# A change to a kernel

A Trainium2 kernel in raw Bass. Each change is traced through the code before it is run; then its result is given, and at the end why.

## The inputs

From the reference program:

~~~python
D_MODEL = 1024
BATCH = 1
SEQ = 512
DEPTH = 1
DEC_BATCH = 8
DEC_SEQ = 1
PAST_LEN = 4096
PAGE_SIZE = 128
MIX_WIDTH = D_MODEL
POOL_WIDTH = MIX_WIDTH // 2
POOL_WINDOWS = (2, 4, 8, 16)
POOL_GROUPS = len(POOL_WINDOWS)
POOL_GROUP_DIM = POOL_WIDTH // POOL_GROUPS
POOL_BUF = max(POOL_WINDOWS) - 1
SSD_WIDTH = MIX_WIDTH - POOL_WIDTH
SSD_HEAD_DIM = 64
SSD_HEADS = SSD_WIDTH // SSD_HEAD_DIM
SSD_GROUPS = 2
SSD_STATE = 64
SSD_CONV = 4
SSD_CHUNK = 128
SSD_BC = SSD_GROUPS * SSD_STATE
CONV_DIM = SSD_WIDTH + 2 * SSD_BC
IN_DIM = POOL_WIDTH + SSD_WIDTH + CONV_DIM + SSD_HEADS
N_EXPERT_GROUPS = 4
EXPERTS_PER_GROUP = 8
EXPERT_TOP_K = 2
EXPERT_FF = 256
PLE_DIM = 256
EPS = 1e-6
kernel_name = 'hybrid_pool_ssd_hmoe_step'
~~~

The reference program's inputs, by name, type and shape:

~~~text
x_prompt: float32 [1, 512, 1024]
x_sample: float32 [8, 1, 1024]
p_prompt: float32 [1, 1, 512, 256]
p_sample: float32 [1, 8, 1, 256]
state_pool: float32 [1, 8, 15, 512]
state_conv: float32 [1, 8, 3, 768]
state_ssm: float32 [1, 8, 8, 64, 64]
norm_mix: float32 [1, 1024]
w_in: float32 [1, 1024, 1800]
pool_lin_w: float32 [1, 4, 128, 128]
pool_lin_b: float32 [1, 4, 128]
pool_scale: float32 [1, 512]
conv_w: float32 [1, 4, 768]
conv_b: float32 [1, 768]
dt_bias: float32 [1, 8]
a_log: float32 [1, 8]
d_skip: float32 [1, 8]
ssd_norm: float32 [1, 512]
w_out: float32 [1, 1024, 1024]
norm_ffn: float32 [1, 1024]
router_grp_w: float32 [1, 1024, 4]
router_grp_b: float32 [1, 4]
router_exp_w: float32 [1, 1024, 32]
router_exp_b: float32 [1, 32]
exp_w_gate: float32 [1, 4, 8, 1024, 256]
exp_w_up: float32 [1, 4, 8, 1024, 256]
exp_w_down: float32 [1, 4, 8, 256, 1024]
norm_ple: float32 [1, 1024]
ple_gate_w: float32 [1, 1024, 1024]
ple_gate_b: float32 [1, 1024]
ple_proj_w: float32 [1, 256, 1024]
norm_final: float32 [1024]
~~~

## The kernel

This version passes the check below. Parts that the changes do not touch are left out, as marked.

~~~python
import concourse.bass as bass
from concourse import mybir
from contextlib import ExitStack
F32 = mybir.dt.float32
BF16 = mybir.dt.bfloat16
I32 = mybir.dt.int32
U32 = mybir.dt.uint32
ALU = mybir.AluOpType
ACT = mybir.ActivationFunctionType
AX = mybir.AxisListType
P = 128
D = 1024
KT = D // P
SEQ, NS = 512, 8
TOK = SEQ + NS
HALF = TOK // 2
NT = 5
ROWS = [128, 128, 128, 128, NS]
PW, NG, WINS, BUF = 512, 4, (2, 4, 8, 16), 15
NH, HD, NST = 8, 64, 64
XT = 6
CONV = XT * P
TAPS = 4
NC_ = SEQ // P
IN_DIM = 1800
NE, FF, PLE = 32, 256, 256
S = 64
EXTRA = 2 * TOK // S
NB = NE + EXTRA
U = 4
NBT = NB + U
NONE = 1 << 20
EPS = 1e-6
GU = KT * 2 * FF
DN = 2 * D
V_MIX, V_PB, V_PS, V_CW, V_CB, V_SN, V_FFN, V_PLE, NV = 0, 8, 12, 16, 40, 46, 50, 58, 66
C_ID, C_CAUSAL, C_BEFORE, C_ONES, C_I2, C_INV, C_POOLSEL, C_IOTA, C_TOKID, C_BAD, C_INVW, C_EPS = (
    0, 128, 256, 384, 512, 576, 640, 672, 704, 709, 714, 718)
NCONST = 719
H_EXP, H_ROW, NHEAD = 0, 512, 1536
# ... lines 41 to 66 left out
def build(nc, a, o):
    ctx = ExitStack()
    with ctx:
        def sem(name):
            return ctx.enter_context(nc.semaphore(name))
        class Steps:
            def __init__(self, eng, own):
                self.eng, self.own, self.n = eng, own, 0
            def __call__(self, ins):
                self.n += 1
                ins.then_inc(self.own, 1)
                self.eng.wait_ge(self.own, self.n)
        top = [0]
        def region(n):
            start = top[0]
            top[0] += (n + 7) // 8 * 8
            return start
# ... lines 84 to 86 left out
        R_dn = region(2 * DN)
        R_aT = region(KT * TOK)
        R_v = region(NG * (SEQ + BUF))
        R_xc = region(XT * TOK)
# ... lines 91 to 94 left out
        R_g = region(2 * D)
# ... lines 96 to 99 left out
        mem = ctx.enter_context(nc.sbuf_tensor("mem", [P, top[0]], F32))
        def at(off, *shape, rows=P):
            n = 1
            for s in shape:
                n *= s
            view = mem[0:rows, off:off + n]
            if len(shape) == 2:
                view = view.rearrange("p (a b) -> p a b", b=shape[1])
            if len(shape) == 3:
                view = view.rearrange("p (a b c) -> p a b c", b=shape[1], c=shape[2])
            return view
        const = at(R_const, NCONST)
# ... lines 112 to 114 left out
        h1 = at(R_x, NT, D)
# ... lines 116 to 127 left out
        junk = at(R_g, D)
# ... lines 129 to 135 left out
        H = at(R_gu, NC_, 512)
        xdtE = at(R_gu + 2048, NC_, 512)
        eE = at(R_gu + 4096, 4, SEQ)
        rsg = at(R_gu + 4096, 2, TOK)
        y = at(R_gu + 6144, 4, SEQ)
        dtw = [at(R_dn + i * TOK, TOK, rows=NH) for i in range(6)]
        M = at(R_dn, NH, SEQ)
        BC = at(R_dn + 2048, 4, 512)
        zeros = at(R_dn + 3584, 512)
        dt = at(R_dt, TOK, rows=NH)
        acs = at(R_dt + TOK, TOK, rows=NH)
        xtok = at(R_g, NC_, 512)
        Btok = at(R_act, NC_, P)
        seg = at(R_row, 2, SEQ)
        Gm = at(R_row + 1024, 2, SEQ)
        hs = at(R_samp, 4, NS * NST)
        stmp = at(R_samp + 2048, 2, NS * NST)
        win = [at(R_xbc + i * 528, 528) for i in range(2)]
        pp = at(R_xbc, NT, D)
        w_pp = at(R_v, 2, D)
        pT = at(R_xc, 2, TOK)
        prow = at(R_xc + 2 * TOK, NT, PLE)
        w_ple = at(R_aT, KT, D)
        bfin = at(R_samp + 1024, D)
        bple = at(R_samp + 2048, D)
        uTr = at(R_tb, 2, KT * P)
        uT = at(R_tb, 2, KT * S)
        G = at(R_g, 2, D, rows=S)
        sg = mem[S:2 * S, R_act:R_act + 2 * FF].rearrange("p (a b) -> p a b", b=FF)
        act_tok = mem[S:2 * S, R_g:R_g + 2 * FF].rearrange("p (a b) -> p a b", b=FF)
        actT = at(R_aT + KT * D, 2, 2 * S)
        ysb = at(R_row, 2, D, rows=S)
        Yg = at(R_gu, 2 * NT, D)
        yout = at(R_gu + 2 * NT * D, NT, D)
        sm = [R_small]
        def small(*shape, rows=P):
            r = at(sm[0], *shape, rows=rows)
            n = 1
            for s in shape:
                n *= s
            sm[0] += n
            assert sm[0] <= R_small + 1136
            return r
# ... lines 179 to 183 left out
        RL = small(NC_, NH)
# ... lines 185 to 198 left out
        idle = small(8)
        wgt = small(NT, 2)
        ro = [R_samp]
        def rout(*shape, base=ro):
            r = at(base[0], *shape)
            n = 1
            for s in shape:
                n *= s
            base[0] += n
            return r
        L = rout(NT, 36)
# ... lines 210 to 223 left out
        rr = rout(NT, 2)
        ovt = rout(NT, 2)
# ... lines 226 to 234 left out
        oh = rout(NT, 2 * NE, base=ro2)
        tmp = rout(NT, 2 * NE, base=ro2)
        assert ro2[0] <= R_dt + 2 * TOK
        vecrow = ctx.enter_context(nc.sbuf_tensor("vecrow", [NV, P], F32))
        slot_i = ctx.enter_context(nc.sbuf_tensor("slot_i", [P, NT, 2], I32))
        int_w = ctx.enter_context(nc.sbuf_tensor("int_w", [P, NE], I32))
        tok_i = ctx.enter_context(nc.sbuf_tensor("tok_i", [P, NT], I32))
        out_i = ctx.enter_context(nc.sbuf_tensor("out_i", [P, NT, 2], I32))
        idx_all = ctx.enter_context(nc.sbuf_tensor("idx_all", [S, NBT], I32))
        idx_i = [ctx.enter_context(nc.sbuf_tensor(f"idx_i{q}", [S, 1], I32)) for q in range(2)]
        btab = ctx.enter_context(nc.sbuf_tensor("btab", [1, NB + 8], I32))
        nloop = ctx.enter_context(nc.sbuf_tensor("nloop", [1, 2], I32))
        PS = [ctx.enter_context(nc.psum_tensor(f"PS{i}", [P, 512], F32)) for i in range(8)]
        u_dram = nc.dram_tensor("u_rows", (TOK, D), F32).ap()
        slots_dram = nc.dram_tensor("slot_tokens", (NBT * S, 1), I32).ap()
        y_dram = nc.dram_tensor("block_rows", (NB * S, D), F32).ap()
        COLS = [("xbc", m, 2 * PW + m * P, P) for m in range(XT)] + [("dt", 0, IN_DIM - NH, NH)]
        COLS += [("z", m, PW + m * P, P) for m in range(4)] + [("v", m, m * P, P) for m in range(NG)]
        ld_bias = sem("ld_bias")
        ld_const = sem("ld_const")
        ld_head = sem("ld_head")
        ld_hs = sem("ld_hs")
# ... lines 257 to 263 left out
        ld_wple = sem("ld_wple")
# ... lines 265 to 274 left out
        s_Y_done = sem("s_Y_done")
# ... lines 276 to 312 left out
        s_g_init = sem("s_g_init")
        s_gated = sem("s_gated")
# ... lines 315 to 317 left out
        s_h9_ready = sem("s_h9_ready")
        s_idle = sem("s_idle")
        s_idx = sem("s_idx")
        s_inproj_done = sem("s_inproj_done")
        s_inproj_out = sem("s_inproj_out")
        s_lg_done = sem("s_lg_done")
        s_lg_out = sem("s_lg_out")
        s_loop_out = sem("s_loop_out")
        s_m_ready = sem("s_m_ready")
        s_mixP_ready = sem("s_mixP_ready")
        s_mix_ready = sem("s_mix_ready")
        s_oh_ready = sem("s_oh_ready")
        s_outp_done = sem("s_outp_done")
        s_outp_out = sem("s_outp_out")
        s_pT_done = sem("s_pT_done")
        s_pT_out = sem("s_pT_out")
        s_pads = sem("s_pads")
        s_pool_done = sem("s_pool_done")
        s_pp_done = sem("s_pp_done")
        s_pp_out = sem("s_pp_out")
        s_r_rstd = sem("s_r_rstd")
# ... lines 339 to 355 left out
        s_u_ready = sem("s_u_ready")
        s_up_done = sem("s_up_done")
        s_vec_T = sem("s_vec_T")
        s_vst_T = sem("s_vst_T")
        s_vst_out = sem("s_vst_out")
        s_vst_ready = sem("s_vst_ready")
        s_xT_done = sem("s_xT_done")
        s_xdtE_ready = sem("s_xdtE_ready")
        s_xn_ready = sem("s_xn_ready")
        s_ysb_free = sem("s_ysb_free")
        slots_filled = sem("slots_filled")
        st_conv = sem("st_conv")
        st_fin = sem("st_fin")
        st_hs = sem("st_hs")
        st_out = sem("st_out")
        st_pool = sem("st_pool")
        st_shift = sem("st_shift")
        st_slots = sem("st_slots")
        st_zeros = sem("st_zeros")
        ld_x = [sem(f"ld_x{i}") for i in range(NT)]
        ld_w = [sem(f"ld_w{i}") for i in range(3)]
        w_full = [sem(f"w_full{i}") for i in range(U)]
        d_full = [sem(f"d_full{i}") for i in range(2)]
        idx_full = sem("idx_full")
        g_full = [sem(f"g_full{i}") for i in range(2)]
        y_written = [sem(f"y_written{i}") for i in range(2)]
        u_stored = [sem(f"u_stored{i}") for i in range(2)]
        yg_full = [sem(f"yg_full{i}") for i in range(NT)]
        block = ctx.enter_context(nc.Block())
        @block.sync
        def _(sp):
            sp.dma_start(const, a["consts"]).then_inc(ld_const, 16)
            for t in range(NT):
                src = a["x_prompt"][0, t * P:(t + 1) * P, :] if t < 4 else a["x_sample"][:, 0, :]
                sp.dma_start(h1[0:ROWS[t], t, :], src).then_inc(ld_x[t], 16)
            w = a["w_in"][0].rearrange("(k p) n -> p k n", p=P)
            for i, (lo, hi) in enumerate([(2 * PW, IN_DIM), (PW, 2 * PW), (0, PW)]):
# ... lines 393 to 408 left out
            sp.wait_ge(s_samp_done, 1)
            for t in range(4):
                sp.dma_start(o["ssm_s"][0, :, 2 * t:2 * t + 2].rearrange("b h p n -> (h p) b n"),
                             hs[:, t].rearrange("p (b n) -> p b n", n=NST)).then_inc(st_hs, 16)
            sp.wait_ge(s_fin_out, 1)
            sp.dma_start(o["ssm_p"][0, 0].rearrange("(t h) p n -> (h p) t n", h=2), fin).then_inc(st_fin, 16)
            sp.wait_ge(s_gated, 4)
            sp.wait_ge(s_mixP_ready, NG)
            sp.dma_start(w_pp, a["ple_proj_w"][0].rearrange("(k p) n -> p k n", p=P)).then_inc(ld_p, 16)
            sp.dma_start(prow[:, 0:4, :], a["p_prompt"][0, 0].rearrange("(t p) n -> p t n", p=P)).then_inc(ld_p, 16)
            sp.dma_start(prow[0:NS, 4, :], a["p_sample"][0, :, 0, :]).then_inc(ld_p, 16)
            def load_gate_up(slot, src_e):
                sp.dma_start(gu[slot][:, 0:KT, :], a["exp_w_gate"][src_e].rearrange("a (k p) f -> p (a k) f", p=P)
                             ).then_inc(w_full[slot], 16)
                sp.dma_start(gu[slot][:, KT:2 * KT, :], a["exp_w_up"][src_e].rearrange("a (k p) f -> p (a k) f", p=P)
                             ).then_inc(w_full[slot], 16)
            def load_down(slot, src_e):
                sp.dma_start(dn[slot], a["exp_w_down"][src_e].rearrange("a (k p) n -> p (a k) n", p=P)
                             ).then_inc(d_full[slot], 16)
            sp.wait_ge(st_fin, 16)
            sp.wait_ge(s_mix_ready, 4)
            for b in range(2):
                load_gate_up(b, bass.ds(b, 1))
                load_down(b, bass.ds(b, 1))
            for t in range(NT):
                sp.wait_ge(s_u_ready, t + 1)
                rows = ROWS[t]
                sp.dma_start(u_dram[t * P:t * P + rows, :], row[0:rows, t % 2, :]).then_inc(u_stored[t % 2], 16)
            sp.wait_ge(st_hs, 64)
            sp.dma_start(bfin, a["norm_final"].unsqueeze(0).to_broadcast((P, D))).then_inc(ld_bias, 16)
            sp.dma_start(bple, a["ple_gate_b"].to_broadcast((P, D))).then_inc(ld_bias, 16)
            sp.wait_ge(s_outp_done, NT)
            for b in range(2, U):
                load_gate_up(b, bass.ds(b, 1))
            sp.wait_ge(s_rt_ready, 1)
            m = sp.value_load(nloop[0:1, 1:2], min_val=NE // U - 1, max_val=NB // U - 1)
            sp.wait_ge(s_pp_out, 2 * NT)
            sp.dma_start(w_ple, a["ple_gate_w"][0].rearrange("(k p) n -> p k n", p=P)).then_inc(ld_wple, 16)
            with sp.Fori(0, m) as i:
                for s in range(U):
                    e = sp.value_load(btab[0:1, bass.ds(i * U + (U + s), 1)], min_val=0, max_val=NE - 1)
                    sp.wait_ge(s_up_done, i * U + (s + 1))
                    load_gate_up(s, bass.ds(e, 1))
                    e = sp.value_load(btab[0:1, bass.ds(i * U + (s + 2), 1)], min_val=0, max_val=NE - 1)
                    sp.wait_ge(s_Y_ready, i * U + (s + 1))
                    load_down(s % 2, bass.ds(e, 1))
            for s in range(2):
                e = sp.value_load(btab[0:1, bass.ds(m * U + (s + 2), 1)], min_val=0, max_val=NE - 1)
                sp.wait_ge(s_Y_ready, m * U + (s + 1))
                load_down(s % 2, bass.ds(e, 1))
            for t in range(NT):
                rows = ROWS[t]
                sp.wait_ge(s_f_y, t + 1)
                dst = o["y_p"][0, t * P:(t + 1) * P, :] if t < 4 else o["y_s"][:, 0, :]
                sp.dma_start(dst, yout[0:rows, t, :]).then_inc(st_out, 16)
            sp.wait_ge(st_out, 16 * NT)
            sp.wait_ge(st_shift, 32)
# ... lines 466 to 469 left out
        def _(pe):
            def transpose(dst, src, n):
                return pe.transpose(dst, src, ident[0:n, 0:n])
# ... lines 473 to 482 left out
            for j in range(2 * NT):
                t, half = j // 2, j % 2
                R = ROWS[t]
# ... lines 486 to 492 left out
            def inproj(j):
                kind, m, col, n = COLS[j]
                pe.wait_ge(ld_w[0 if j <= XT else 1 if kind == "z" else 2], 16)
                if j >= 2:
                    pe.wait_ge(s_inproj_out, j - 1)
                for k in range(KT):
                    for h in range(2):
                        ins = pe.matmul(PS[2 * (j % 2) + h][0:n, 0:HALF], w_in[:, k, col:col + n],
                                        aT[:, k, h * HALF:(h + 1) * HALF], start=(k == 0), stop=(k == KT - 1))
                ins.then_inc(s_inproj_done, 1)
# ... lines 503 to 554 left out
            def head_row(h):
                pe.wait_ge(s_scan1_out, 17)
                if h >= 4:
                    pe.wait_ge(s_R_out, h - 3)
                pe.matmul(PS[4 + h % 4][:, :], headc[:, H_ROW + h * P:H_ROW + (h + 1) * P], acs[:, 0:SEQ],
                          start=True, stop=True).then_inc(s_R_done, 1)
# ... lines 561 to 573 left out
            for h in range(NH):
# ... lines 575 to 579 left out
                if h % 2:
                    ins.then_inc(s_Y_done, 1)
            for t in range(4):
                rows = slice(64 * (t // 2), 64 * (t // 2) + 64)
# ... lines 584 to 601 left out
            for g in range(NG):
# ... lines 603 to 607 left out
                if g >= 1:
                    pe.wait_ge(s_mixP_ready, g)
                for h in range(2):
                    ins = pe.matmul(PS[6 + h][:, 0:HALF], w_lin[:, g, :], mixT[:, g, h * HALF:(h + 1) * HALF],
# ... lines 612 to 620 left out
            def outproj(t):
                R = ROWS[t]
                if t == 0:
                    pe.wait_ge(ld_wout, 16)
                    pe.wait_ge(s_mixP_ready, NG)
                    pe.wait_ge(s_mix_ready, 4)
                if t >= 2:
# ... lines 628 to 633 left out
            def u_rows(t):
                R = ROWS[t]
# ... lines 636 to 647 left out
            def route(t):
                R = ROWS[t]
                pe.wait_ge(s_uTr_out, 2 * t + 2)
                pe.wait_ge(ld_rt, 64)
                for k in range(KT):
                    ins = pe.matmul(PS[6][0:R, t * 36:(t + 1) * 36], uTr[:, t % 2, k * P:k * P + R],
                                    w_rt[:, k, :], start=(k == 0), stop=(k == KT - 1))
                ins.then_inc(s_lg_done, 1)
# ... lines 656 to 668 left out
            for t in range(NT):
                R = ROWS[t]
                if t >= 1:
                    pe.wait_ge(s_pT_out, t)
                for q in range(2):
                    ins = transpose(PS[7][:, q * P:q * P + R], prow[0:R, t, q * P:(q + 1) * P], R)
                ins.then_inc(s_pT_done, 1)
                if t == 1:
                    route(3)
                    u_rows(4)
            route(4)
            def pleproj(t):
                R = ROWS[t]
                for h in range(2):
# ... lines 683 to 686 left out
                    if j >= 4:
                        pe.wait_ge(s_pp_out, j - 3)
                    for q in range(2):
                        ins = pe.matmul(PS[j % 4][0:R, :], pT[:, q, t * P:t * P + R], w_pp[:, q, h * 512:(h + 1) * 512],
                                        start=(q == 0), stop=(q == 1))
                    ins.then_inc(s_pp_done, 1)
            pleproj(0)
            pe.wait_ge(s_oh_ready, 1)
# ... lines 695 to 706 left out
            pe.wait_ge(g_full[0], 16)
            def block_rows(b2):
                for k in range(KT):
                    ins = transpose(PS[6 + b2][:, k * S:(k + 1) * S], G[:, b2, k * P:(k + 1) * P], S)
                ins.then_inc(s_T_done, 1)
            block_rows(0)
            pe.wait_ge(s_pp_out, 2 * NT)
            with pe.Fori(0, n) as i:
                for s in range(U):
# ... lines 716 to 725 left out
                    pe.wait_ge(s_act_ready, i * U + (s + 1))
                    pe.wait_ge(s_ysb_free, i * U + (s + 1))
                    for f in range(2):
                        ins = pe.matmul(PS[2][:, f * S:(f + 1) * S], act_tok[:, s % 2, f * P:(f + 1) * P], ident[S:2 * S, S:2 * S],
# ... lines 730 to 738 left out
            def v_rows(t):
                R = ROWS[t]
                pe.wait_ge(s_f_v, t + 1)
                for half in range(2):
                    if t >= 1:
                        pe.wait_ge(s_f_vT, 2 * t - 1 + half)
                    for q in range(4):
                        k = 4 * half + q
                        ins = transpose(PS[6 + half][:, q * P:q * P + R], row[0:R, t % 2, k * P:(k + 1) * P], R)
                    ins.then_inc(s_f_T, 1)
            def gates(t):
                R = ROWS[t]
                pe.wait_ge(s_f_vT, 2 * t + 2)
                if t == 0:
                    pe.wait_ge(ld_wple, 16)
                if t >= 2:
                    pe.wait_ge(s_f_gb, 2 * t - 2)
                for h in range(2):
                    for k in range(KT):
                        ins = pe.matmul(PS[2 * (t % 2) + h][0:R, :], uTr[:, t % 2, k * P:k * P + R],
                                        w_ple[:, k, h * 512:(h + 1) * 512], start=(k == 0), stop=(k == KT - 1))
                    ins.then_inc(s_f_g, 1)
# ... lines 761 to 766 left out
        def _(act):
            step = Steps(act, own_act)
            A = act.activation
# ... lines 770 to 789 left out
            act.dma_start(w_rt[:, :, 4:36], a["router_exp_w"][0].rearrange("(k p) n -> p k n", p=P)).then_inc(ld_rt, 16)
            act.dma_start(rbias[:, 0:4], a["router_grp_b"].to_broadcast((P, 4))).then_inc(ld_rt, 16)
            act.dma_start(rbias[:, 4:36], a["router_exp_b"].to_broadcast((P, NE))).then_inc(ld_rt, 16)
            def rms(t, src, j, squares, ready):
                R = ROWS[t]
                step(A(squares[0:R, :], src, ACT.Square, accum_out=ss[0:R, j:j + 1]))
                A(rms_[0:R, j:j + 1], ss[0:R, j:j + 1], ACT.Sqrt, bias=eps[0:R, :], scale=1.0 / D).then_inc(ready, 1)
# ... lines 797 to 801 left out
            A(xcs[:, :, :, 0:3], PS[7][:, 0:144].rearrange("p (m b k) -> p m b k", b=NS, k=3), ACT.Copy)
            A(vsum, PS[7][:, 256:256 + NG * NS].rearrange("p (g b) -> p g b", b=NS), ACT.Copy).then_inc(s_states_in, 1)
            def out(j):
                kind, m, _, n = COLS[j]
# ... lines 806 to 822 left out
            def conv_silu(m):
                act.wait_ge(s_conv_pre, m + 1)
                A(xc[:, m, 0:SEQ], xc[:, m, 0:SEQ], ACT.Silu).then_inc(s_conv_out, 1)
# ... lines 826 to 848 left out
            def seg_exp(h):
                act.wait_ge(s_R_out, h + 1)
                A(seg[:, h % 2, :], seg[:, h % 2, :], ACT.Exp).then_inc(s_seg_exp, 1)
# ... lines 852 to 867 left out
            for t in range(4):
                act.wait_ge(s_gated, t + 1)
                A(zs[:, t, 0:SEQ], y[:, t, :], ACT.Square)
                A(zs[:, t, SEQ:TOK], ys[:, t, :], ACT.Square).then_inc(s_sq_out, 1)
# ... lines 872 to 875 left out
                      bias=eps, scale=1.0 / (2 * P)).then_inc(s_gn_ln, 1)
            act.wait_ge(s_gn_ln, 4)
            for g in range(2):
                A(rsg[:, g, :], rsg[:, g, :], ACT.Exp, scale=-0.5).then_inc(s_gn_out, 1)
            for t in range(NT):
                act.wait_ge(s_outp_out, t + 1)
                rms(t, h1[0:ROWS[t], t, :], 5 + t, junk, s_r_rstd)
            for t in range(NT):
                R = ROWS[t]
                act.wait_ge(s_pT_done, t + 1)
                A(pT[:, :, t * P:t * P + R], PS[7][:, 0:2 * P].rearrange("p (q c) -> p q c", c=P)[:, :, 0:R],
                  ACT.Copy).then_inc(s_pT_out, 1)
            def pp_out(j):
                R = ROWS[j // 2]
                act.wait_ge(s_pp_done, j + 1)
                A(pp[0:R, j // 2, (j % 2) * 512:(j % 2 + 1) * 512], PS[j % 4][0:R, :], ACT.Copy).then_inc(s_pp_out, 1)
            pp_out(0)
            pp_out(1)
# ... lines 894 to 900 left out
            with act.Fori(0, n) as i:
                for s in range(U):
                    act.wait_ge(s_up_done, i * U + (s + 1))
                    A(sg[:, s % 2, :], PS[0][0:S, 0:FF], ACT.Silu).then_inc(s_sg_ready, 1)
                    act.wait_ge(s_Y_ready, i * U + (s + 1))
                    act.wait_ge(y_written[s % 2], i * 32 + 16 * (s // 2 + 1))
                    A(ysb[:, s % 2, 0:512], PS[4][0:S, :], ACT.Copy)
                    A(ysb[:, s % 2, 512:1024], PS[5][S:2 * S, :], ACT.Copy).then_inc(s_ysb_free, 1)
                    act.wait_ge(s_ysb_free, i * U + (s + 2))
                    act.dma_start(y_dram[bass.ds(i * (U * S) + s * S, S), :], ysb[:, s % 2, :]).then_inc(y_written[s % 2], 16)
            def norm_h2(t):
                act.wait_ge(s_f_h2, t + 1)
                rms(t, h1[0:ROWS[t], t, :], 10 + t, yout[:, t, :], s_f_rstd)
            def final(t):
                R = ROWS[t]
                act.wait_ge(s_f_gb, 2 * t + 2)
                A(Yg[0:R, 2 * t, :], Yg[0:R, 2 * t, :], ACT.Sigmoid).then_inc(s_f_sig, 1)
                act.wait_ge(s_f_h3, t + 1)
                rms(t, h1[0:R, t, :], 15 + t, yout[:, t, :], s_f_r2)
# ... lines 920 to 925 left out
        @block.gpsimd
        def _(pool):
            step = Steps(pool, own_pool)
            step(pool.memset(idle[:, :], 0.0))
            pool.memset(xbc[:, :, 0:TAPS - 1], 0.0)
            pool.memset(v[:, :, 0:BUF], 0.0).then_inc(s_pads, 1)
            step(pool.memset(zeros, 0.0))
            step(pool.memset(int_w[:, :], NONE))
            pool.dma_start(slots_dram.rearrange("(p s) a -> p (s a)", s=NBT * S // P), int_w[:, 0:NBT * S // P]
                           ).then_inc(st_slots, 16)
            pool.wait_ge(s_inproj_out, XT)
            pool.dma_start(y_dram[NE * S:NB * S, :].rearrange("(p r) (h n) -> p (r h) n", p=P, n=512),
                           zeros.unsqueeze(1).to_broadcast((P, EXTRA * S * 2 // P, 512))).then_inc(st_zeros, 16)
            pool.tensor_copy(cst[:, :, 0:3], xbc[:, :, SEQ:SEQ + 3])
            pool.tensor_copy(cst[:, :, 3:11], xcs[:, :, :, 3]).then_inc(s_cst_ready, 1)
            pool.wait_ge(s_scan1_out, 17)
            pool.wait_ge(ld_hs, 64)
            def bn(view):
                return view.rearrange("p (b n) -> p b n", n=NST)
# ... lines 945 to 961 left out
            for g in range(NG):
# ... lines 963 to 975 left out
                pool.tensor_tensor(mixT[:, g, 0:SEQ], mixT[:, g, 0:SEQ], v[:, g, BUF:BUF + SEQ], ALU.subtract).then_inc(s_m_ready, 1)
            pool.wait_ge(s_m_ready, NG)
            pool.wait_ge(s_rt_ready, 1)
            pool.wait_ge(st_slots, 16)
            for t in range(NT):
                R = ROWS[t]
                for k in range(2):
                    pool.indirect_dma_start(slots_dram, bass.IndirectOffsetOnAxis(ap=slot_i[0:R, t, k:k + 1], axis=0),
                                            tok_i[0:R, t:t + 1], None).then_inc(slots_filled, 16)
            pool.wait_ge(slots_filled, 16 * 2 * NT)
            pool.dma_start(idx_all[:, :], slots_dram.rearrange("(s b) a -> s (b a)", b=NBT)).then_inc(idx_full, 16)
            n = pool.value_load(nloop[0:1, 0:1], min_val=NE // U, max_val=NB // U)
            pool.wait_ge(u_stored[0], 48)
            pool.wait_ge(u_stored[1], 32)
            pool.wait_ge(s_g_init, 1)
            pool.wait_ge(idx_full, 16)
            for q in range(2):
                pool.memset(idle[:, 5 + q:6 + q], 0.0).then_inc(y_written[q], 16)
            def idle_step(before):
                pool.wait_ge(s_idle, before)
                pool.tensor_tensor(idle[:, 0:1], idle[:, 1:2], idle[:, 2:3], ALU.add).then_inc(s_idle, 1)
            pool.tensor_tensor(idle[:, 0:1], idle[:, 1:2], idle[:, 2:3], ALU.add).then_inc(s_idle, 1)
            def gather(q):
                pool.indirect_dma_start(G[:, q, :], None, u_dram, bass.IndirectOffsetOnAxis(ap=idx_i[q][:, 0:1], axis=0),
                                        bounds_check=TOK - 1, oob_is_err=False).then_inc(g_full[q], 16)
            for q in range(2):
                pool.tensor_copy(idx_i[q][:, :], idx_all[:, q:q + 1]).then_inc(s_idx, 1)
            pool.wait_ge(s_idx, 2)
            for q in range(2):
                gather(q)
            with pool.Fori(0, n) as i:
                for s in range(U):
                    pool.wait_ge(s_T_done, i * U + (s + 1))
                    pool.wait_ge(g_full[s % 2], i * 32 + 16 * (s // 2 + 1))
                    idle_step(i * 3 * U + (3 * s + 1))
                    pool.tensor_copy(idx_i[s % 2][:, :], idx_all[:, bass.ds(i * U + (s + 2), 1)]).then_inc(s_idle, 1)
                    idle_step(i * 3 * U + (3 * s + 3))
                    gather(s % 2)
            pool.wait_ge(y_written[0], n * 32 + 16)
            pool.wait_ge(y_written[1], n * 32 + 16)
            pool.wait_ge(s_idle, n * 3 * U + 1)
            pool.tensor_tensor(idle[:, 0:1], idle[:, 1:2], idle[:, 2:3], ALU.add).then_inc(s_loop_out, 1)
            pool.wait_ge(s_loop_out, 1)
            for t in range(NT):
                R = ROWS[t]
                for k in range(2):
                    pool.indirect_dma_start(Yg[0:R, 2 * t + k, :], None, y_dram,
                                            bass.IndirectOffsetOnAxis(ap=out_i[0:R, t, k:k + 1], axis=0)
                                            ).then_inc(yg_full[t], 16)
        @block.vector
        def _(dve):
            step = Steps(dve, own_dve)
            tt, ts, stt = dve.tensor_tensor, dve.tensor_scalar, dve.scalar_tensor_tensor
            def last(ins, signal, count):
                ins.then_inc(signal, 1)
                dve.wait_ge(signal, count)
            def tiles(bank, n=4):
                return bank.rearrange("p (c l) -> p c l", l=bank.shape[1] // n)
            def gains(col, k, n, m):
                return vec[:, col + k:col + k + n].unsqueeze(2).to_broadcast((P, n, m))
            dve.wait_ge(s_vec_T, 1)
            step(dve.tensor_copy(vec, PS[6][:, 0:NV]))
            def norm_x(t):
                R = ROWS[t]
                dve.wait_ge(s_rstd_x, t + 1)
                step(dve.reciprocal(rstd[0:R, t:t + 1], rms_[0:R, t:t + 1]))
                if t >= 2:
                    dve.wait_ge(s_xT_done, 2 * (t - 1))
                ts(row[0:R, t % 2, :], h1[0:R, t, :], rstd[0:R, t:t + 1], None, ALU.mult).then_inc(s_xn_ready, 1)
            def take_x(j):
                t, half = j // 2, j % 2
                R = ROWS[t]
                dve.wait_ge(s_xT_done, j + 1)
                tt(aT[:, 4 * half:4 * half + 4, t * P:t * P + R], tiles(PS[4 + j % 2][:, :])[:, :, 0:R],
                   gains(V_MIX, 4 * half, 4, R), ALU.mult).then_inc(s_aT_taken, 1)
# ... lines 1051 to 1075 left out
            dve.wait_ge(s_inproj_out, XT + 1)
            stt(neg, raw, -1.0, raw, ALU.mult, ALU.min).then_inc(s_dt_neg, 1)
            dve.wait_ge(s_dt_exp, 1)
            last(ts(u, e, 1.0, None, ALU.add), s_dt_u, 1)
# ... lines 1080 to 1094 left out
            for kind in range(2):
                tt(stmp[:, kind, :].rearrange("p (b n) -> p b n", n=NST),
                   xc[:, 4 + kind, SEQ:TOK].unsqueeze(2).to_broadcast((P, NS, NST)), i2, ALU.mult).then_inc(s_diag_ready, 1)
            dve.wait_ge(s_cst_ready, 1)
            for t in range(4):
# ... lines 1100 to 1113 left out
                dve.wait_ge(s_scan1_done, 9 + c)
                dve.tensor_copy(xtok[:, c, :], PS[4 + c][:, :]).then_inc(s_scan1_out, 1)
            dve.wait_ge(s_scan1_done, 13)
            dve.tensor_copy(dx, PS[4][:, 0:4 * (NS + 1)].rearrange("p (t b) -> p t b", b=NS + 1)).then_inc(s_scan1_out, 1)
            for q in range(4):
                dve.wait_ge(s_scan1_done, 14 + q)
                if q == 3:
                    dve.wait_ge(st_zeros, 16)
                dve.tensor_copy(BC[:, q, :], PS[5 + q % 3][:, :]).then_inc(s_scan1_out, 1)
            dve.wait_ge(s_scan1_out, 17)
            def head_seg(h):
                dve.wait_ge(s_R_done, h + 1)
                bank = PS[4 + h % 4]
                dve.tensor_copy(RL[:, :, h], tiles(bank[:, :])[:, :, P - 1])
                for c in range(NC_):
                    cc = slice(c * P, (c + 1) * P)
                    ins = ts(seg[:, h % 2, cc], bank[:, cc], acsT[:, c, h:h + 1], 0.0, ALU.subtract, ALU.min)
                ins.then_inc(s_R_out, 1)
            def head_scores(h):
                dve.wait_ge(s_seg_exp, h + 1)
                if h == 4:
                    dve.wait_ge(s_samp_done, 1)
                last(tt(M[:, h, :], seg[:, h % 2, :], Gm[:, h // 4, :], ALU.mult), s_M_ready, h + 1)
# ... lines 1137 to 1145 left out
            for c in range(NC_):
                tt(xdtE[:, c, :].rearrange("p (h q) -> p h q", q=HD), xtok[:, c, :].rearrange("p (h q) -> p h q", q=HD),
                   te[:, c, :].unsqueeze(2).to_broadcast((P, NH, HD)), ALU.mult).then_inc(s_xdtE_ready, 1)
            dve.wait_ge(s_S_done, 1)
            last(dve.tensor_copy(H[:, 0, :], PS[4][:, :]), s_S_out, 1)
# ... lines 1151 to 1156 left out
            for t in range(4):
                D_col = dx[:, t, NS:NS + 1]
                dve.wait_ge(s_Y_done, t + 1)
                step(stt(y[:, t, :], xc[:, t, 0:SEQ], D_col, PS[t][:, :], ALU.mult, ALU.add))
                dve.wait_ge(s_YO_done, t + 1)
# ... lines 1162 to 1167 left out
            for g in range(NG):
                dve.wait_ge(s_pool_done, g + 1)
                for h in range(2):
                    ins = ts(mixT[:, g, h * HALF:(h + 1) * HALF], PS[6 + h][:, 0:HALF], vec[:, V_PB + g:V_PB + g + 1],
                             vec[:, V_PS + g:V_PS + g + 1], ALU.add, ALU.mult)
                ins.then_inc(s_mixP_ready, 1)
            for t in range(4):
                dve.wait_ge(s_gn_out, t // 2 + 1)
                wn = vec[:, V_SN + t:V_SN + t + 1]
                stt(mixT[:, 4 + t, 0:SEQ], y[:, t, :], wn, rsg[:, t // 2, 0:SEQ], ALU.mult, ALU.mult)
                stt(mixT[:, 4 + t, SEQ:TOK], ys[:, t, :], wn, rsg[:, t // 2, SEQ:TOK], ALU.mult, ALU.mult).then_inc(s_mix_ready, 1)
            def residual(t):
                R = ROWS[t]
                dve.wait_ge(s_outp_done, t + 1)
                for h in range(2):
                    hh = slice(h * 512, (h + 1) * 512)
                    ins = tt(h1[0:R, t, hh], PS[2 * (t % 2) + h][0:R, :], h1[0:R, t, hh], ALU.add)
                ins.then_inc(s_outp_out, 1)
            def norm_u(t):
                R = ROWS[t]
                dve.wait_ge(s_r_rstd, t + 1)
                step(dve.reciprocal(rstd[0:R, 5 + t:6 + t], rms_[0:R, 5 + t:6 + t]))
                if t < 2:
                    dve.wait_ge(st_pool, 32)
                else:
                    dve.wait_ge(u_stored[t % 2], 16 * (t // 2))
                    dve.wait_ge(s_uTr_done, 2 * (t - 1))
                ts(row[0:R, t % 2, :], h1[0:R, t, :], rstd[0:R, 5 + t:6 + t], None, ALU.mult).then_inc(s_u_ready, 1)
            def take_rows(bank, t, half, gain_col, signal):
                R = ROWS[t]
                tt(uTr[:, t % 2, :].rearrange("p (k c) -> p k c", c=P)[:, 4 * half:4 * half + 4, 0:R],
                   tiles(bank[:, :])[:, :, 0:R], gains(gain_col, 4 * half, 4, R), ALU.mult).then_inc(signal, 1)
            def take_u(t):
                if t >= 2:
                    dve.wait_ge(s_lg_done, t - 1)
                for half in range(2):
                    dve.wait_ge(s_uTr_done, 2 * t + half + 1)
                    take_rows(PS[4 + half], t, half, V_FFN, s_uTr_out)
            def take_logits(t):
                R = ROWS[t]
                dve.wait_ge(s_lg_done, t + 1)
                last(tt(L[0:R, t, :], PS[6][0:R, t * 36:(t + 1) * 36], rbias[0:R, :], ALU.add), s_lg_out, t + 1)
# ... lines 1210 to 1282 left out
            step(stt(rr, rq, -float(S), rk, ALU.mult, ALU.add))
            step(ts(cmp0, rq, 0.5, None, ALU.is_gt))
            step(tt(ovt, ovt, rq, ALU.add))
            step(stt(ovt, ovt, float(NE - 1), eid, ALU.add, ALU.subtract))
            step(tt(ovt, ovt, cmp0, ALU.mult))
            step(tt(ovt, ovt, eid, ALU.add))
            step(stt(cmp0, rr, float(NBT), ovt, ALU.mult, ALU.add))
            step(dve.tensor_copy(si, cmp0))
            step(stt(rr, ovt, float(S), rr, ALU.mult, ALU.add))
            step(dve.tensor_copy(out_i[:, :, :], rr))
            step(dve.tensor_copy(tok_i[:, :], const[:, C_TOKID:C_TOKID + NT]))
            t16 = tmp[0:1, :, :].rearrange("p t e -> p (t e)")
            for j in range(0, EXTRA, 8):
                tj = t16[:, 0:8 * NE].rearrange("p (j e) -> p j e", e=NE)
                step(tt(tj, ove[0:1, :].unsqueeze(1).to_broadcast((1, 8, NE)),
                        iota[0:1, j:j + 8].unsqueeze(2).to_broadcast((1, 8, NE)), ALU.is_le))
                step(dve.tensor_reduce(rk.rearrange("p t k -> p (t k)")[0:1, 0:8], tj, AX.X, ALU.add))
                step(ts(btab[:, NE + j:NE + j + 8], rk.rearrange("p t k -> p (t k)")[0:1, 0:8], float(NE - 1), None, ALU.min))
            step(dve.tensor_copy(btab[:, 0:NE], iota[0:1, :]))
            step(ts(rk[0:1, 0, :], ove[0:1, NE - 1:NE].to_broadcast((1, 2)), float(NE + U - 1), None, ALU.add))
            step(dve.tensor_copy(nloop[:, :], rk[0:1, 0, :]))
            step(ts(nloop[:, :], nloop[:, :], 2, None, ALU.arith_shift_right))
            ts(nloop[:, 1:2], nloop[:, 1:2], -1, None, ALU.add).then_inc(s_rt_ready, 1)
            dve.memset(G, 0.0).then_inc(s_g_init, 1)
            dve.memset(idle[:, 4:5], 0.0).then_inc(s_ysb_free, 1)
            def take_block(b2):
                tt(uT[:, b2, :].rearrange("p (k c) -> p k c", c=S), PS[6 + b2][:, :].rearrange("p (k c) -> p k c", c=S),
                   gains(V_FFN, 0, KT, S), ALU.mult).then_inc(s_uT_ready, 1)
            n = dve.value_load(nloop[0:1, 0:1], min_val=NE // U, max_val=NB // U)
            dve.wait_ge(s_T_done, 1)
            take_block(0)
            dve.wait_ge(s_pp_out, 2 * NT)
            with dve.Fori(0, n) as i:
                for s in range(U):
# ... lines 1317 to 1319 left out
                    dve.wait_ge(s_actT_done, i * U + (s + 1))
                    dve.tensor_copy(actT[:, s % 2, :], PS[2][:, 0:2 * S]).then_inc(s_actT_ready, 1)
                    dve.wait_ge(s_T_done, i * U + (s + 2))
                    take_block((s + 1) % 2)
            def combine(t):
                R = ROWS[t]
                dve.wait_ge(yg_full[t], 32)
                step(stt(h1[0:R, t, :], Yg[0:R, 2 * t, :], wgt[0:R, t, 0:1], h1[0:R, t, :], ALU.mult, ALU.add))
                stt(h1[0:R, t, :], Yg[0:R, 2 * t + 1, :], wgt[0:R, t, 1:2], h1[0:R, t, :], ALU.mult, ALU.add).then_inc(s_f_h2, 1)
                dve.wait_ge(s_f_rstd, t + 1)
                step(dve.reciprocal(rstd[0:R, 10 + t:11 + t], rms_[0:R, 10 + t:11 + t]))
                if t >= 2:
                    dve.wait_ge(s_f_T, 2 * (t - 1))
                ts(row[0:R, t % 2, :], h1[0:R, t, :], rstd[0:R, 10 + t:11 + t], None, ALU.mult).then_inc(s_f_v, 1)
            def take_v(t):
                if t >= 2:
                    dve.wait_ge(s_f_g, 2 * (t - 1))
                for half in range(2):
                    dve.wait_ge(s_f_T, 2 * t + half + 1)
                    take_rows(PS[6 + half], t, half, V_PLE, s_f_vT)
            def finish(t):
                R = ROWS[t]
# ... lines 1342 to 1350 left out
                step(dve.reciprocal(rstd[0:R, 15 + t:16 + t], rms_[0:R, 15 + t:16 + t]))
                stt(yout[0:R, t, :], h1[0:R, t, :], rstd[0:R, 15 + t:16 + t], bfin[0:R, :], ALU.mult, ALU.mult).then_inc(s_f_y, 1)
            dve.wait_ge(ld_bias, 32)
            combine(0)
# ... lines 1355 to 1362 left out
_INS = ["x_prompt", "x_sample", "p_prompt", "p_sample", "state_pool", "state_conv", "state_ssm", "norm_mix",
# ... lines 1364 to 1366 left out
_OUTS = [("y_p", (1, SEQ, D)), ("y_s", (NS, 1, D)), ("pool_p", (1, 1, BUF, PW)), ("conv_p", (1, 1, TAPS - 1, CONV)),
         ("ssm_p", (1, 1, NH, HD, NST)), ("pool_s", (1, NS, BUF, PW)), ("conv_s", (1, NS, TAPS - 1, CONV)),
         ("ssm_s", (1, NS, NH, HD, NST))]
def kernel(**inputs):
# ... lines 1371 to 1379 left out
    a = {k[3:]: nc.dram_tensor(k, v.shape, F32, kind="ExternalInput").ap() for k, v in arrays.items()}
    o = {name: nc.dram_tensor(f"out_{name}", shape, F32, kind="ExternalOutput").ap() for name, shape in _OUTS}
# ... lines 1382 to 1385 left out
~~~

## The check

Each version is built for the chip and then run in the instruction-level simulator with its race detector on. The run must end, and the outputs must be finite and agree with the reference within bounds. A version can fail by a data race, a semaphore race, a deadlock, NaN or inf, wrong values, a read of memory that it has not written, or a refusal by the build. The simulator fills memory that was never written with NaN and refuses most reads of bytes that still belong to an earlier tile.

## Change 1, to the kernel above

~~~diff
--- before.py
+++ after.py
@@ -141,7 +141,6 @@
         dtw = [at(R_dn + i * TOK, TOK, rows=NH) for i in range(6)]
         M = at(R_dn, NH, SEQ)
         BC = at(R_dn + 2048, 4, 512)
-        zeros = at(R_dn + 3584, 512)
         dt = at(R_dt, TOK, rows=NH)
         acs = at(R_dt + TOK, TOK, rows=NH)
         xtok = at(R_g, NC_, 512)
@@ -152,9 +151,9 @@
         stmp = at(R_samp + 2048, 2, NS * NST)
         win = [at(R_xbc + i * 528, 528) for i in range(2)]
         pp = at(R_xbc, NT, D)
-        w_pp = at(R_v, 2, D)
-        pT = at(R_xc, 2, TOK)
-        prow = at(R_xc + 2 * TOK, NT, PLE)
+        w_pp = at(R_g, 2, D)
+        pT = at(R_aT + KT * D, 2, TOK)
+        prow = at(R_dn + DN, NT, PLE)
         w_ple = at(R_aT, KT, D)
         bfin = at(R_samp + 1024, D)
         bple = at(R_samp + 2048, D)
@@ -238,16 +237,17 @@
         vecrow = ctx.enter_context(nc.sbuf_tensor("vecrow", [NV, P], F32))
         slot_i = ctx.enter_context(nc.sbuf_tensor("slot_i", [P, NT, 2], I32))
         int_w = ctx.enter_context(nc.sbuf_tensor("int_w", [P, NE], I32))
-        tok_i = ctx.enter_context(nc.sbuf_tensor("tok_i", [P, NT], I32))
-        out_i = ctx.enter_context(nc.sbuf_tensor("out_i", [P, NT, 2], I32))
+        tok_i = ctx.enter_context(nc.sbuf_tensor("tok_i", [P, NT, 2], I32))
+        out_all = ctx.enter_context(nc.sbuf_tensor("out_all", [S, NBT], I32))
         idx_all = ctx.enter_context(nc.sbuf_tensor("idx_all", [S, NBT], I32))
+        out_i = [ctx.enter_context(nc.sbuf_tensor(f"out_i{q}", [S, 1], I32)) for q in range(2)]
         idx_i = [ctx.enter_context(nc.sbuf_tensor(f"idx_i{q}", [S, 1], I32)) for q in range(2)]
         btab = ctx.enter_context(nc.sbuf_tensor("btab", [1, NB + 8], I32))
         nloop = ctx.enter_context(nc.sbuf_tensor("nloop", [1, 2], I32))
         PS = [ctx.enter_context(nc.psum_tensor(f"PS{i}", [P, 512], F32)) for i in range(8)]
         u_dram = nc.dram_tensor("u_rows", (TOK, D), F32).ap()
         slots_dram = nc.dram_tensor("slot_tokens", (NBT * S, 1), I32).ap()
-        y_dram = nc.dram_tensor("block_rows", (NB * S, D), F32).ap()
+        y_dram = nc.dram_tensor("choice_rows", (2 * TOK, D), F32).ap()
         COLS = [("xbc", m, 2 * PW + m * P, P) for m in range(XT)] + [("dt", 0, IN_DIM - NH, NH)]
         COLS += [("z", m, PW + m * P, P) for m in range(4)] + [("v", m, m * P, P) for m in range(NG)]
         ld_bias = sem("ld_bias")
@@ -322,7 +322,6 @@
         s_inproj_out = sem("s_inproj_out")
         s_lg_done = sem("s_lg_done")
         s_lg_out = sem("s_lg_out")
-        s_loop_out = sem("s_loop_out")
         s_m_ready = sem("s_m_ready")
         s_mixP_ready = sem("s_mixP_ready")
         s_mix_ready = sem("s_mix_ready")
@@ -359,6 +358,7 @@
         s_vst_T = sem("s_vst_T")
         s_vst_out = sem("s_vst_out")
         s_vst_ready = sem("s_vst_ready")
+        s_y_out = sem("s_y_out")
         s_xT_done = sem("s_xT_done")
         s_xdtE_ready = sem("s_xdtE_ready")
         s_xn_ready = sem("s_xn_ready")
@@ -371,7 +371,6 @@
         st_pool = sem("st_pool")
         st_shift = sem("st_shift")
         st_slots = sem("st_slots")
-        st_zeros = sem("st_zeros")
         ld_x = [sem(f"ld_x{i}") for i in range(NT)]
         ld_w = [sem(f"ld_w{i}") for i in range(3)]
         w_full = [sem(f"w_full{i}") for i in range(U)]
@@ -412,8 +411,7 @@
                              hs[:, t].rearrange("p (b n) -> p b n", n=NST)).then_inc(st_hs, 16)
             sp.wait_ge(s_fin_out, 1)
             sp.dma_start(o["ssm_p"][0, 0].rearrange("(t h) p n -> (h p) t n", h=2), fin).then_inc(st_fin, 16)
-            sp.wait_ge(s_gated, 4)
-            sp.wait_ge(s_mixP_ready, NG)
+            sp.wait_ge(s_Y_done, 4)
             sp.dma_start(w_pp, a["ple_proj_w"][0].rearrange("(k p) n -> p k n", p=P)).then_inc(ld_p, 16)
             sp.dma_start(prow[:, 0:4, :], a["p_prompt"][0, 0].rearrange("(t p) n -> p t n", p=P)).then_inc(ld_p, 16)
             sp.dma_start(prow[0:NS, 4, :], a["p_sample"][0, :, 0, :]).then_inc(ld_p, 16)
@@ -429,7 +427,7 @@
             sp.wait_ge(s_mix_ready, 4)
             for b in range(2):
                 load_gate_up(b, bass.ds(b, 1))
-                load_down(b, bass.ds(b, 1))
+            load_down(0, bass.ds(0, 1))
             for t in range(NT):
                 sp.wait_ge(s_u_ready, t + 1)
                 rows = ROWS[t]
@@ -440,10 +438,11 @@
             sp.wait_ge(s_outp_done, NT)
             for b in range(2, U):
                 load_gate_up(b, bass.ds(b, 1))
+            sp.dma_start(w_ple, a["ple_gate_w"][0].rearrange("(k p) n -> p k n", p=P)).then_inc(ld_wple, 16)
+            sp.wait_ge(s_pT_done, NT)
+            load_down(1, bass.ds(1, 1))
             sp.wait_ge(s_rt_ready, 1)
             m = sp.value_load(nloop[0:1, 1:2], min_val=NE // U - 1, max_val=NB // U - 1)
-            sp.wait_ge(s_pp_out, 2 * NT)
-            sp.dma_start(w_ple, a["ple_gate_w"][0].rearrange("(k p) n -> p k n", p=P)).then_inc(ld_wple, 16)
             with sp.Fori(0, m) as i:
                 for s in range(U):
                     e = sp.value_load(btab[0:1, bass.ds(i * U + (U + s), 1)], min_val=0, max_val=NE - 1)
@@ -456,6 +455,12 @@
                 e = sp.value_load(btab[0:1, bass.ds(m * U + (s + 2), 1)], min_val=0, max_val=NE - 1)
                 sp.wait_ge(s_Y_ready, m * U + (s + 1))
                 load_down(s % 2, bass.ds(e, 1))
+            sp.wait_ge(y_written[0], m * 32 + 48)
+            sp.wait_ge(y_written[1], m * 32 + 48)
+            for t in range(NT):
+                sp.dma_start(Yg[0:ROWS[t], 2 * t:2 * t + 2, :],
+                             y_dram[2 * t * P:2 * (t * P + ROWS[t]), :].rearrange("(p k) n -> p k n", k=2)
+                             ).then_inc(yg_full[t], 16)
             for t in range(NT):
                 rows = ROWS[t]
                 sp.wait_ge(s_f_y, t + 1)
@@ -879,7 +884,7 @@
                 A(rsg[:, g, :], rsg[:, g, :], ACT.Exp, scale=-0.5).then_inc(s_gn_out, 1)
             for t in range(NT):
                 act.wait_ge(s_outp_out, t + 1)
-                rms(t, h1[0:ROWS[t], t, :], 5 + t, junk, s_r_rstd)
+                rms(t, h1[0:ROWS[t], t, :], 5 + t, pp[:, NT - 1, :], s_r_rstd)
             for t in range(NT):
                 R = ROWS[t]
                 act.wait_ge(s_pT_done, t + 1)
@@ -906,8 +911,6 @@
                     act.wait_ge(y_written[s % 2], i * 32 + 16 * (s // 2 + 1))
                     A(ysb[:, s % 2, 0:512], PS[4][0:S, :], ACT.Copy)
                     A(ysb[:, s % 2, 512:1024], PS[5][S:2 * S, :], ACT.Copy).then_inc(s_ysb_free, 1)
-                    act.wait_ge(s_ysb_free, i * U + (s + 2))
-                    act.dma_start(y_dram[bass.ds(i * (U * S) + s * S, S), :], ysb[:, s % 2, :]).then_inc(y_written[s % 2], 16)
             def norm_h2(t):
                 act.wait_ge(s_f_h2, t + 1)
                 rms(t, h1[0:ROWS[t], t, :], 10 + t, yout[:, t, :], s_f_rstd)
@@ -929,13 +932,10 @@
             step(pool.memset(idle[:, :], 0.0))
             pool.memset(xbc[:, :, 0:TAPS - 1], 0.0)
             pool.memset(v[:, :, 0:BUF], 0.0).then_inc(s_pads, 1)
-            step(pool.memset(zeros, 0.0))
             step(pool.memset(int_w[:, :], NONE))
             pool.dma_start(slots_dram.rearrange("(p s) a -> p (s a)", s=NBT * S // P), int_w[:, 0:NBT * S // P]
                            ).then_inc(st_slots, 16)
             pool.wait_ge(s_inproj_out, XT)
-            pool.dma_start(y_dram[NE * S:NB * S, :].rearrange("(p r) (h n) -> p (r h) n", p=P, n=512),
-                           zeros.unsqueeze(1).to_broadcast((P, EXTRA * S * 2 // P, 512))).then_inc(st_zeros, 16)
             pool.tensor_copy(cst[:, :, 0:3], xbc[:, :, SEQ:SEQ + 3])
             pool.tensor_copy(cst[:, :, 3:11], xcs[:, :, :, 3]).then_inc(s_cst_ready, 1)
             pool.wait_ge(s_scan1_out, 17)
@@ -981,13 +981,13 @@
                 R = ROWS[t]
                 for k in range(2):
                     pool.indirect_dma_start(slots_dram, bass.IndirectOffsetOnAxis(ap=slot_i[0:R, t, k:k + 1], axis=0),
-                                            tok_i[0:R, t:t + 1], None).then_inc(slots_filled, 16)
+                                            tok_i[0:R, t, k:k + 1], None).then_inc(slots_filled, 16)
             pool.wait_ge(slots_filled, 16 * 2 * NT)
-            pool.dma_start(idx_all[:, :], slots_dram.rearrange("(s b) a -> s (b a)", b=NBT)).then_inc(idx_full, 16)
+            pool.dma_start(out_all[:, :], slots_dram.rearrange("(s b) a -> s (b a)", b=NBT)).then_inc(idx_full, 16)
             n = pool.value_load(nloop[0:1, 0:1], min_val=NE // U, max_val=NB // U)
             pool.wait_ge(u_stored[0], 48)
             pool.wait_ge(u_stored[1], 32)
-            pool.wait_ge(s_g_init, 1)
+            pool.wait_ge(s_g_init, 2)
             pool.wait_ge(idx_full, 16)
             for q in range(2):
                 pool.memset(idle[:, 5 + q:6 + q], 0.0).then_inc(y_written[q], 16)
@@ -1007,21 +1007,17 @@
                 for s in range(U):
                     pool.wait_ge(s_T_done, i * U + (s + 1))
                     pool.wait_ge(g_full[s % 2], i * 32 + 16 * (s // 2 + 1))
-                    idle_step(i * 3 * U + (3 * s + 1))
+                    pool.wait_ge(y_written[s % 2], i * 32 + 16 * (s // 2 + 1))
+                    idle_step(i * 4 * U + (4 * s + 1))
                     pool.tensor_copy(idx_i[s % 2][:, :], idx_all[:, bass.ds(i * U + (s + 2), 1)]).then_inc(s_idle, 1)
-                    idle_step(i * 3 * U + (3 * s + 3))
+                    pool.tensor_copy(out_i[s % 2][:, :], out_all[:, bass.ds(i * U + s, 1)]).then_inc(s_idle, 1)
+                    idle_step(i * 4 * U + (4 * s + 3))
                     gather(s % 2)
-            pool.wait_ge(y_written[0], n * 32 + 16)
-            pool.wait_ge(y_written[1], n * 32 + 16)
-            pool.wait_ge(s_idle, n * 3 * U + 1)
-            pool.tensor_tensor(idle[:, 0:1], idle[:, 1:2], idle[:, 2:3], ALU.add).then_inc(s_loop_out, 1)
-            pool.wait_ge(s_loop_out, 1)
-            for t in range(NT):
-                R = ROWS[t]
-                for k in range(2):
-                    pool.indirect_dma_start(Yg[0:R, 2 * t + k, :], None, y_dram,
-                                            bass.IndirectOffsetOnAxis(ap=out_i[0:R, t, k:k + 1], axis=0)
-                                            ).then_inc(yg_full[t], 16)
+                    pool.wait_ge(s_ysb_free, i * U + (s + 2))
+                    pool.tensor_tensor(idle[:, 7:8], idle[:, 1:2], idle[:, 2:3], ALU.add).then_inc(s_y_out, 1)
+                    pool.indirect_dma_start(y_dram, bass.IndirectOffsetOnAxis(ap=out_i[s % 2][:, 0:1], axis=0),
+                                            ysb[:, s % 2, :], None, bounds_check=2 * TOK - 1, oob_is_err=False
+                                            ).then_inc(y_written[s % 2], 16)
         @block.vector
         def _(dve):
             step = Steps(dve, own_dve)
@@ -1117,8 +1113,6 @@
             dve.tensor_copy(dx, PS[4][:, 0:4 * (NS + 1)].rearrange("p (t b) -> p t b", b=NS + 1)).then_inc(s_scan1_out, 1)
             for q in range(4):
                 dve.wait_ge(s_scan1_done, 14 + q)
-                if q == 3:
-                    dve.wait_ge(st_zeros, 16)
                 dve.tensor_copy(BC[:, q, :], PS[5 + q % 3][:, :]).then_inc(s_scan1_out, 1)
             dve.wait_ge(s_scan1_out, 17)
             def head_seg(h):
@@ -1288,9 +1282,10 @@
             step(tt(ovt, ovt, eid, ALU.add))
             step(stt(cmp0, rr, float(NBT), ovt, ALU.mult, ALU.add))
             step(dve.tensor_copy(si, cmp0))
-            step(stt(rr, ovt, float(S), rr, ALU.mult, ALU.add))
-            step(dve.tensor_copy(out_i[:, :, :], rr))
-            step(dve.tensor_copy(tok_i[:, :], const[:, C_TOKID:C_TOKID + NT]))
+            for k in range(2):
+                ins = ts(rr[:, :, k], const[:, C_TOKID:C_TOKID + NT], 2.0, float(k), ALU.mult, ALU.add)
+            step(ins)
+            step(dve.tensor_copy(tok_i[:, :, :], rr))
             t16 = tmp[0:1, :, :].rearrange("p t e -> p (t e)")
             for j in range(0, EXTRA, 8):
                 tj = t16[:, 0:8 * NE].rearrange("p (j e) -> p j e", e=NE)
@@ -1303,7 +1298,10 @@
             step(dve.tensor_copy(nloop[:, :], rk[0:1, 0, :]))
             step(ts(nloop[:, :], nloop[:, :], 2, None, ALU.arith_shift_right))
             ts(nloop[:, 1:2], nloop[:, 1:2], -1, None, ALU.add).then_inc(s_rt_ready, 1)
+            dve.wait_ge(s_pp_done, 2 * NT)
             dve.memset(G, 0.0).then_inc(s_g_init, 1)
+            dve.wait_ge(idx_full, 16)
+            ts(idx_all[:, :], out_all[:, :], 1, None, ALU.arith_shift_right).then_inc(s_g_init, 1)
             dve.memset(idle[:, 4:5], 0.0).then_inc(s_ysb_free, 1)
             def take_block(b2):
                 tt(uT[:, b2, :].rearrange("p (k c) -> p k c", c=S), PS[6 + b2][:, :].rearrange("p (k c) -> p k c", c=S),
@@ -1323,7 +1321,7 @@
                     take_block((s + 1) % 2)
             def combine(t):
                 R = ROWS[t]
-                dve.wait_ge(yg_full[t], 32)
+                dve.wait_ge(yg_full[t], 16)
                 step(stt(h1[0:R, t, :], Yg[0:R, 2 * t, :], wgt[0:R, t, 0:1], h1[0:R, t, :], ALU.mult, ALU.add))
                 stt(h1[0:R, t, :], Yg[0:R, 2 * t + 1, :], wgt[0:R, t, 1:2], h1[0:R, t, :], ALU.mult, ALU.add).then_inc(s_f_h2, 1)
                 dve.wait_ge(s_f_rstd, t + 1)
~~~

### Trace

1. The hunks in order.
 - `zeros` goes. `w_pp` moves to `R_g`, `pT` to `R_aT + KT * D`, and `prow` to `R_dn + DN`.
 - `tok_i` gains a k axis. `out_all` and `out_i[0..1]` are new. `y_dram` becomes (2*TOK, D).
 - `s_loop_out` and `st_zeros` go, and `s_y_out` arrives.
 - SP: the PLE loads wait `s_Y_done` 4; `load_down(1)` waits `s_pT_done`; `w_ple` loads earlier; SP loads `Yg` after both `y_written`.
 - ACT: the squares go to `pp[:, NT - 1, :]`, and the y store is removed.
 - Pool: the zero store goes, the slots land in `out_all`, and `s_g_init` is awaited at 2. The loop gets four `s_idle` increments per step and an indirect y scatter. The final gathers go.
 - DVE: the `st_zeros` wait goes, and `rr` becomes 2*token+k. `idx_all` is `out_all` shifted right by 1, and `yg_full` is awaited at 16.

2. Moved PLE buffers. `w_pp` takes 2048 words at `R_g`, the same as `xtok`. `sp.wait_ge(s_Y_done, 4)` covers the PE reads. The earlier `s_fin_out` wait follows the DVE state pass that comes after the `xdtE` multiplies. `prow` takes 1280 words from `R_dn + 2048`, over `M` and `BC`. Readers of `M` are closed by `s_Y_done`. Use of `BC` in the sample work is closed by `sp.wait_ge(s_samp_done, 1)`.

3. Does the second down slot overwrite `prow`? `dn[1]` is that range. `load_down(1)` now comes after `sp.wait_ge(s_pT_done, NT)`, when the transposes of all five `prow` tiles are complete. SP has already stored the u rows by then, so the PE path through `route(3)` does not wait on SP.

4. `pT` and `w_ple`. TOK is 520, so `R_aT` has 4160 words, `R_v` 2112 and `R_xc` 3120, 9392 in all. `w_ple` uses 0..8191 and `pT` 8192..9231, so they are disjoint and inside. `actT` shares the start of `pT`, but DVE waits `s_pp_out` at 10 before the loop. The `w_ple` load follows `s_outp_done` 5. Some aliases of the region are in omitted lines, so nothing is claimed about those.

5. `G` over `w_pp`: `dve.wait_ge(s_pp_done, 2 * NT)` precedes `dve.memset(G, 0.0)`. PE computes the projections before its `g_full[0]` wait as printed; the rest of `pleproj` is left out. `act_tok` in the upper half of `R_g` is used only after that. The ACT squares now write `pp` tile 4, words 4096..5119 of `pp`, above the two `win` buffers (1056 words). The later `pp_out` is on ACT too, and `step` waited for each square.

6. Start-up cycle? Pool fills `out_all` and then waits `s_g_init` 2. DVE waits `idx_full` 16, whose DMA was issued before that Pool wait. DVE then shifts and increments to 2. No cycle exists.

7. Values. EXTRA is 16, NB 48, NBT 52. Token 519 with k=1 gives 1039, the last row of `y_dram`; shifted, it is 519. An empty slot is 1048576 and shifts to 524288. Both exceed their bounds of 1039 and 519 and are skipped. Every (token, k) owns one row, so `Yg` does not need the zero fill. The two `ts` on `rr` write disjoint columns, and the second one's increment is awaited.

8. `y_written`. Each starts at 16. ACT at i=0, s=0 and s=1 waits 16; at s=2 it waits 32, met by the scatter of s=0. At i=1, s=0 it waits 48, met by two scatters. At the end SP waits m*32+48 = n*32+16, which equals the full count. `Yg` then overwrites weight slots whose matmuls precede those rows. One DMA gives 16 on `yg_full`, as awaited.

9. `s_ysb_free`. DVE gives 1, and ACT gives s+2 after step s. Pool waits i*U+s+2 before the scatter. `gather(s % 2)` is issued before this wait, and block s+1 was gathered in step s-1, so no deadlock follows. `idle[:, 7:8]` lies within 8 columns. Its repeat write is separated by the next step's `s_idle` waits: the idx copy of step s+1 is issued after the earlier write and is awaited before the next write.

10. `s_idle` by hand. Before the loop it is 1. At i=0, s=0, `idle_step(1)` raises it to 2, the `idx_i[0]` copy to 3, and the `out_i[0]` copy to 4. The second call is `idle_step(i * 4 * U + (4 * s + 3))`, which waits for 3 and then raises it to 5. At s=1 the first wait is 5, the copies give 7 and 8, and the second wait is 7. At i=1, s=0 the numbers are 17, 19, 20 and a wait of 19. At i=n-1, s=3 the copies give 16n-1 and 16n, and the wait is 16n-1. The counts never strand a wait.

11. Which copy does that second wait cover? At s=0 the value 3 is reached when the `idx_i` copy is complete, which suffices for `gather(0)`. The `out_i` copy, the increment to 4, is not covered. What orders it before the scatter that reads `out_i[s % 2][:, 0:1]`? The lines between are `gather(s % 2)`, `pool.wait_ge(s_ysb_free, i * U + (s + 2))` and the `idle[:, 7:8]` add, whose `s_y_out` nobody awaits. The next `s_idle` wait, for 5, comes after the scatter has been issued.

12. Could `s_ysb_free` carry the order indirectly? Its increment comes from ACT after `s_Y_ready` and `y_written[s % 2]`. For s=0 these depend on block 0's matmuls and on the initial `y_written`. Block 1's rows were gathered before the loop. At a middle step, such as s=2, `y_written[0]` at 32 comes from the scatter of s=0, and the gathers needed were issued in step 1 or before. None of these follows the current `out_i` copy. The second `idle_step` add is queued after the copy, but its completion is not awaited either.

13. Does queue order on Pool supply the order? The Trainium skill's GPSIMD Engine Reference says consecutive Pool instructions are not a barrier between the Q7 cores, and that a dependent one needs a wait on the producer's semaphore. `out_i` spans 64 partitions, hence four cores, while descriptors are generated by a pair of cores. So on that rule queue order does not supply the order between the writes of `out_i` and the index read at the scatter. The unchanged start-up code shows the awaited form: two `idx_i` copies, then `pool.wait_ge(s_idx, 2)`, then the gathers.

14. The reverse direction, overwriting `out_i` while an old scatter reads it, is closed by `pool.wait_ge(y_written[s % 2], i * 32 + 16 * (s // 2 + 1))`. The write of `idx_i` against its old gather is closed by the `g_full` wait.

15. Weighing. The buffer moves, the values, `y_written` and the start-up all close on printed lines. What remains is the `out_i` copy against the indirect scatter's index read, unordered at every block because the wait stands at 4s+3 while that copy makes 4s+4. It is met at the first loop step, before any output value could be wrong. The forecast is a data race on `out_i`. The doubt is whether the detector treats Pool program order as covering a DMA's index read.

Verdict before the run: it fails with a data race (chance of passing: 15 in 100).

### Result

The version failed with a data race.

~~~text
RaceCondition: Single-core race (core 0)
READ(out_i0) without proper synchronization with prior op WRITE(out_i0) which is Pool instruction #109, but this READ is only synchronized with Pool instructions through #108.
Prior Instruction I-2107 :  PL TensorCopy out=[dt.int32@out_i0_set:[[1, 64], [1, 1]]] in=[dt.int32@out_all_set:R[Pool_tmp_2108][[52, 64], [1, 1]]]  update:S[s_idle]++1
Current Instruction I-2121 :  PL DMACopy out=[dt.float32@choice_rows_set:[[1024, 1040], [1, 1024]]] in=[dt.float32@mem_set+40888:[[52792, 64], [1, 1024]], dt.int32@out_i0_set:[[1, 64], [1, 1]], R[Pool_val_1039_2119]] queue=qPoolDynamic mode=Copy oob_is_err=False cce_op=AluOpType.bypass single_packet=False ant_dge_precooked=False  update:S[y_written0]+=16
~~~

## Trying a fix

Step 11 found this. Pool instruction #109, I-2107, is the `out_i[0]` copy whose `s_idle` increment the second `idle_step` leaves uncounted; I-2121 is the scatter reading `out_i0`. "Through #108" fits the wait at 4s+3, one increment short; both parities share that line.

~~~diff
--- before.py
+++ after.py
@@ -1012,5 +1012,5 @@
                     pool.tensor_copy(idx_i[s % 2][:, :], idx_all[:, bass.ds(i * U + (s + 2), 1)]).then_inc(s_idle, 1)
                     pool.tensor_copy(out_i[s % 2][:, :], out_all[:, bass.ds(i * U + s, 1)]).then_inc(s_idle, 1)
-                    idle_step(i * 4 * U + (4 * s + 3))
+                    idle_step(i * 4 * U + (4 * s + 4))
                     gather(s % 2)
                     pool.wait_ge(s_ysb_free, i * U + (s + 2))
~~~

At s=0 the count is 2 after the first add, then 3 and 4 after the copies, so a wait for 4 can be met and covers both index copies before the gather and the scatter. The next step still starts at 5, and no total changes. The remaining risk is a fault hidden behind the first scatter: overlapping scatters into `y_dram`, or the later `Yg` loads. Disjoint rows and the `y_written` counts make that unlikely. Chance of passing: 84 in 100.

The patched version stopped with an error in the simulator.

~~~text
RuntimeError: Attempt to update semaphore #238 y_written0 in software dma but it must start at 0 and instead its value is 16
~~~

### A second try, on top of the first

The first fault is gone: the run no longer reports `out_i0`, and a second fault hidden behind it shows. A software DMA may only begin using a semaphore that stands at 0; `y_written0` stood at 16. That 16 is the increment of `pool.memset(idle[:, 5 + q:6 + q], 0.0)`. Change 1 moved the y store from `act.dma_start` to Pool's `indirect_dma_start`, a software DMA, and left the memset as primer. `y_written[1]` has the same slip. A repair can let software DMAs make every increment and keep the first waits for 16, SP's `m * 32 + 48` included. A primer DMA into `out_i[q]` does so: `slots_filled` was awaited, and the first `out_i` copy already waits for 16. Dropping the primer would mean changing the counts in three places.

~~~diff
--- before.py
+++ after.py
@@ -991,5 +991,5 @@
             pool.wait_ge(idx_full, 16)
             for q in range(2):
-                pool.memset(idle[:, 5 + q:6 + q], 0.0).then_inc(y_written[q], 16)
+                pool.dma_start(out_i[q][:, :], slots_dram[0:S, :]).then_inc(y_written[q], 16)
             def idle_step(before):
                 pool.wait_ge(s_idle, before)
~~~

Each `y_written` now starts at 0 for its first software DMA and reaches 16 when the primer lands, so every printed count stays. The primer's source is complete and its 64 values are overwritten before any scatter reads them. Each scatter is issued after Pool and ACT have waited for the previous count. New risk: the 64-element load itself. Still unseen are the scatters into `y_dram`, the `Yg` loads and the final values, which the trace closes on printed lines. Chance of passing: 80 in 100.

The patched version passed the check.

The passing run confirms the two edits together, not on a chip. Together they cure both faults; the second hunk was run only on top of the first. The gather now waits for the `out_i` copy too, although it reads only `idx_i`. Its own wait could stay at 4s+3 if a second wait, for 4s+5, stood just before the scatter; that form was not run. The `s_y_out` add remains, awaited by nothing. Correction: for "three places", four printed waits carry `y_written` counts, two of them on SP.

## Why change 1 failed

The rule for the index tile is the one in step 13. Before the change, a wait at 3s+3 covered the one index copy in the step, and the y store was a plain `act.dma_start` with a computed row address, so it read no index tile.

The second fault has its own rule: the DMA page of the Trainium skill asks for a semaphore dedicated to the DMA and at 0 at its first use. The simulator enforced this once the store became a software DMA; with ACT issuing the store, the memset primer had passed.

Whether a chip is exposed to the first fault too is not run.

The trace in hindsight. The forecast was right about the first failure. Step 11 decided it, with the counts of step 10; steps 12 and 13 ruled out the indirect covers. Steps 8 and 15 fell short: step 8 recounted `y_written` from 16 without asking whether a software DMA may begin there, and step 15 then held `y_written` to be closed. The run after the first try showed otherwise. Steps 2 to 5 rest partly on left-out lines: the state pass, the definition of `dn`, region aliases and `pleproj`. What step 8 says of `Yg` over the weight slots rests on the left-out definition of `gu` and lines of the PE loop. So step 15 also went too far in saying that the buffer moves all close on printed lines, and the second try in saying the same of the `Yg` loads. The first result settles the doubt in step 15: the checker does not accept Pool program order for a DMA's index read. The patched version keeps the moved buffers and the value arithmetic, and its pass supports those closures in the simulator only.

To carry over. When a Pool loop gains another instruction that increments a counted semaphore, recount every wait, and check that the one before an indirect DMA reaches the count of the copy that wrote its index tile, not of the copy before it. When a DMA moves to Pool, check also that its completion semaphore stands at 0 before its first software DMA.
